# Intra-chunk score product of the HGRN2 mixer: splitting each 128-token chunk's score block into column halves

A Trainium2 kernel in Tile, reviewed for correctness before it was run.

## The reference

~~~python
import jax, jax.numpy as jnp
from jax import lax
import numpy as np
D_MODEL = 1024
BATCH = 1
SEQ = 512
DEPTH = 2
N_MIXERS = 2
N_ATT_LAYERS = (DEPTH + 1) // 2
N_HGRN_LAYERS = DEPTH // 2
FOX_HEADS = 16
FOX_HEAD_DIM = D_MODEL // FOX_HEADS
FOX_Q_BLOCK = 128
HGRN_EXPAND = 128
HGRN_HEADS = D_MODEL // HGRN_EXPAND
HGRN_DK = HGRN_EXPAND
HGRN_DV = D_MODEL // HGRN_HEADS
HGRN_CHUNK = 64
FFN_DIM = 2816
CONV_WIDTH = 3
RMS_EPS = 1e-6
kernel_name = "fox_hgrn2_convffn_hybrid"
def rmsnorm(x, g):
    x32 = x.astype(jnp.float32)
    y = x32 * lax.rsqrt(jnp.mean(x32 * x32, axis=-1, keepdims=True) + RMS_EPS)
    return (y * g.astype(jnp.float32)).astype(x.dtype)
def fox_mixer(h, w_in, b_f, w_out):
    B, S, D = h.shape
    H, hd, QB = FOX_HEADS, FOX_HEAD_DIM, FOX_Q_BLOCK
    nqb = S // QB
    proj = h @ w_in
    q, k, v, fl = jnp.split(proj, [D, 2 * D, 3 * D], axis=-1)
    logf = jax.nn.log_sigmoid((fl + b_f).astype(jnp.float32))
    c = jnp.cumsum(logf, axis=1).transpose(0, 2, 1)
    qb = q.reshape(B, nqb, QB, H, hd).transpose(1, 0, 3, 2, 4)
    k = k.reshape(B, S, H, hd).transpose(0, 2, 1, 3)
    v = v.reshape(B, S, H, hd).transpose(0, 2, 1, 3)
    cqb = c.reshape(B, H, nqb, QB).transpose(2, 0, 1, 3)
    starts = jnp.arange(nqb, dtype=jnp.int32) * QB
    s_pos = jnp.arange(S, dtype=jnp.int32)
    scale = 1.0 / np.sqrt(hd)
    def block(args):
        qi, cqi, st = args
        logits = jnp.einsum('bhqd,bhkd->bhqk', qi, k).astype(jnp.float32) * scale
        logits = logits + (cqi[..., :, None] - c[:, :, None, :])
        t_pos = st + jnp.arange(QB, dtype=jnp.int32)
        logits = jnp.where(s_pos[None, :] <= t_pos[:, None], logits, -jnp.inf)
        p = jax.nn.softmax(logits, axis=-1)
        return jnp.einsum('bhqk,bhkd->bhqd', p.astype(v.dtype), v)
    o = lax.map(block, (qb, cqb, starts))
    o = o.transpose(1, 0, 3, 2, 4).reshape(B, S, D)
    return o @ w_out
def hgrn2_mixer(h, w_in, lb, onorm_g, w_out):
    B, S, D = h.shape
    H, Dk, Dv, C = HGRN_HEADS, HGRN_DK, HGRN_DV, HGRN_CHUNK
    nc = S // C
    proj = h @ w_in
    q, fl, i, g = jnp.split(proj, 4, axis=-1)
    q = jax.nn.silu(q).astype(jnp.float32)
    f = lb + (1.0 - lb) * jax.nn.sigmoid(fl.astype(jnp.float32))
    k = 1.0 - f
    logf = jnp.log(f)
    def to_chunks(t, d):
        return t.reshape(B, nc, C, H, d).transpose(0, 3, 1, 2, 4)
    q, k, logf = to_chunks(q, Dk), to_chunks(k, Dk), to_chunks(logf, Dk)
    iv = to_chunks(i.astype(jnp.float32), Dv)
    b = jnp.cumsum(logf, axis=3)
    b_last = b[..., -1:, :]
    q_dec = q * jnp.exp(b)
    k_inv = k * jnp.exp(-b)
    k_state = k * jnp.exp(b_last - b)
    A = jnp.einsum('bhncd,bhnsd->bhncs', q_dec, k_inv)
    causal = jnp.tril(jnp.ones((C, C), dtype=bool))
    A = jnp.where(causal, A, 0.0)
    o_intra = jnp.einsum('bhncs,bhnsv->bhncv', A, iv)
    U = jnp.einsum('bhnsd,bhnsv->bhndv', k_state, iv)
    decay = jnp.exp(b_last[..., 0, :])
    def step(state, xs):
        dec, u = xs
        return dec[..., None] * state + u, state
    s0 = jnp.zeros((B, H, Dk, Dv), jnp.float32)
    _, s_prev = lax.scan(step, s0, (jnp.moveaxis(decay, 2, 0), jnp.moveaxis(U, 2, 0)))
    s_prev = jnp.moveaxis(s_prev, 0, 2)
    o = o_intra + jnp.einsum('bhncd,bhndv->bhncv', q_dec, s_prev)
    o = o.transpose(0, 2, 3, 1, 4).reshape(B, S, H, Dv)
    o = o * lax.rsqrt(jnp.mean(o * o, axis=-1, keepdims=True) + RMS_EPS)
    o = o * onorm_g.astype(jnp.float32).reshape(H, Dv)
    o = o.reshape(B, S, D).astype(h.dtype) * jax.nn.silu(g)
    return o @ w_out
def conv_ffn(h, w_up, conv_w, conv_b, w_down):
    S = h.shape[1]
    u = h @ w_up
    up = jnp.pad(u, ((0, 0), (CONV_WIDTH - 1, 0), (0, 0)))
    y = conv_b
    for j in range(CONV_WIDTH):
        y = y + conv_w[j] * up[:, j:j + S]
    gate, val = jnp.split(y, 2, axis=-1)
    return (jax.nn.silu(gate) * val) @ w_down
def setup_inputs(seed: int = 0) -> dict:
    key = jax.random.key(seed)
    ks = jax.random.split(key, 16)
    D, F = D_MODEL, FFN_DIM
    nrm = lambda k, shape, s: jax.random.normal(k, shape, jnp.float32) * s
    return {
        "x": nrm(ks[0], (BATCH, SEQ, D), 1.0),
        "att_norm_g": 1.0 + nrm(ks[1], (N_ATT_LAYERS, D), 0.02),
        "att_w_in": nrm(ks[2], (N_ATT_LAYERS, D, 3 * D + FOX_HEADS), D ** -0.5),
        "att_b_f": 3.0 + nrm(ks[3], (N_ATT_LAYERS, FOX_HEADS), 0.5),
        "att_w_out": nrm(ks[4], (N_ATT_LAYERS, D, D), D ** -0.5),
        "hgrn_norm_g": 1.0 + nrm(ks[5], (N_HGRN_LAYERS, D), 0.02),
        "hgrn_w_in": nrm(ks[6], (N_HGRN_LAYERS, D, 4 * D), D ** -0.5),
        "hgrn_lb_logits": nrm(ks[7], (DEPTH, D), 0.1),
        "hgrn_onorm_g": 1.0 + nrm(ks[8], (N_HGRN_LAYERS, D), 0.02),
        "hgrn_w_out": nrm(ks[9], (N_HGRN_LAYERS, D, D), D ** -0.5),
        "ffn_norm_g": 1.0 + nrm(ks[10], (DEPTH, D), 0.02),
        "ffn_w_up": nrm(ks[11], (DEPTH, D, 2 * F), D ** -0.5),
        "ffn_conv_w": nrm(ks[12], (DEPTH, CONV_WIDTH, 2 * F), CONV_WIDTH ** -0.5),
        "ffn_conv_b": nrm(ks[13], (DEPTH, 2 * F), 0.02),
        "ffn_w_down": nrm(ks[14], (DEPTH, F, D), F ** -0.5),
        "final_norm_g": 1.0 + nrm(ks[15], (D,), 0.02),
    }
def reference(x, att_norm_g, att_w_in, att_b_f, att_w_out, hgrn_norm_g, hgrn_w_in,
              hgrn_lb_logits, hgrn_onorm_g, hgrn_w_out, ffn_norm_g, ffn_w_up,
              ffn_conv_w, ffn_conv_b, ffn_w_down, final_norm_g):
    sm = jax.nn.softmax(hgrn_lb_logits.astype(jnp.float32), axis=0)
    lower_bounds = jnp.cumsum(sm, axis=0) - sm[0:1]
    for layer in range(DEPTH):
        j = layer // N_MIXERS
        if layer % N_MIXERS == 0:
            x = x + fox_mixer(rmsnorm(x, att_norm_g[j]), att_w_in[j], att_b_f[j], att_w_out[j])
        else:
            x = x + hgrn2_mixer(rmsnorm(x, hgrn_norm_g[j]), hgrn_w_in[j],
                                lower_bounds[layer], hgrn_onorm_g[j], hgrn_w_out[j])
        x = x + conv_ffn(rmsnorm(x, ffn_norm_g[layer]), ffn_w_up[layer], ffn_conv_w[layer],
                         ffn_conv_b[layer], ffn_w_down[layer])
    return rmsnorm(x, final_norm_g)
_first_inputs = setup_inputs
def setup_inputs(seed=0):
    import zlib
    import numpy as np
    out = dict(_first_inputs(seed))
    spreads = {}
    factors = {}
    for name, (base, spread) in spreads.items():
        noise = np.random.default_rng([zlib.crc32(name.encode()), seed]).standard_normal(out[name].shape)
        drawn = base * np.exp(spread * noise) if base else spread * noise
        out[name] = __import__('jax').numpy.asarray(drawn.astype(out[name].dtype))
    for name, factor in factors.items():
        out[name] = (out[name] * factor).astype(out[name].dtype)
    return out
_narrow_inputs = setup_inputs
def setup_inputs(seed=0):
    out = dict(_narrow_inputs(seed))
    wider = {'att_norm_g': 4.7,
     'hgrn_norm_g': 4.32,
     'hgrn_lb_logits': 9.69,
     'hgrn_onorm_g': 7.0,
     'ffn_norm_g': 3.04,
     'final_norm_g': 3.22}
    for name, times in wider.items():
        mean = out[name].mean()
        out[name] = (mean + times * (out[name] - mean)).astype(out[name].dtype)
    return out
_drawn_inputs = setup_inputs
def setup_inputs(seed=0):
    import zlib
    import numpy as np
    out = dict(_drawn_inputs(seed))
    spreads = {}
    factors = {}
    for name, (base, spread) in spreads.items():
        noise = np.random.default_rng([zlib.crc32(name.encode()), seed]).standard_normal(out[name].shape)
        drawn = base * np.exp(spread * noise) if base else spread * noise
        out[name] = __import__('jax').numpy.asarray(drawn.astype(out[name].dtype))
    for name, factor in factors.items():
        out[name] = (out[name] * factor).astype(out[name].dtype)
    return out
~~~

## The kernel before

This version produced NaN or inf:

~~~text
NonfiniteError: A0_5555 has 350 nonfinite elements, 0.5340576171875%
~~~

~~~python
from contextlib import ExitStack
import concourse.bass as bass
import concourse.tile as tile
from concourse import mybir
from concourse.masks import make_identity
from concourse._compat import with_exitstack
F32 = mybir.dt.float32
F32R = mybir.dt.float32r
U32 = mybir.dt.uint32
AF = mybir.ActivationFunctionType
ALU = mybir.AluOpType
AX = mybir.AxisListType
PSUM = bass.MemoryType.PSUM
P = 128
D = 1024
S = 512
NB = D // P
NT = S // P
HEADS = 16
HD = 64
FFN = 2816
NF = FFN // P
HH = 8
EPS = 1e-6
BIG = -1.0e30
G_ATT, G_HGRN, G_FFN, G_FIN, G_ON, G_LB = 0, 1, 2, 4, 5, 6
OFF = (0, 512, 1024, 896)
@with_exitstack
def trunk(ctx, tc, xT, gains, convs, bf, wqkv, wf, wo, wup, wdn, wh, wi, who, out):
    nc = tc.nc
    V, A, PE, G = nc.vector, nc.scalar, nc.tensor, nc.gpsimd
    cpool = ctx.enter_context(tc.tile_pool(name="cpool", bufs=1))
    wpool = ctx.enter_context(tc.tile_pool(name="wpool", bufs=4))
    xgpool = ctx.enter_context(tc.tile_pool(name="xgpool", bufs=1))
    ps = ctx.enter_context(tc.tile_pool(name="ps", bufs=3, space=PSUM))
    def bank(name):
        return ps.tile([P, S], F32, tag="b", name=name)
    def side(name):
        return ps.tile([P, S], F32, tag="s", name=name)
    def lbank(name):
        return ps.tile([P, S], F32, tag="lg", name=name, bufs=2)
    gn = cpool.tile([P, 8, NB], F32, name="gn")
    ident = cpool.tile([P, P], F32, name="ident")
    make_identity(nc, ident)
    ones = cpool.tile([P, P], F32, name="ones")
    G.memset(ones, 1.0)
    epst = cpool.tile([P, 1], F32, name="epst")
    G.memset(epst, EPS)
    def split(dst_h, dst_l, src):
        A.copy(dst_h, src)
        V.tensor_tensor(dst_l, src, dst_h.bitcast(F32), op=ALU.subtract)
    def chunk(ap, n, name):
        raw = wpool.tile([P, 1024], F32, tag="raw", name=f"raw_{name}", bufs=2)
        nc.sync.dma_start(raw[:, :n], ap)
        h = wpool.tile([P, 1024], F32R, tag="wh", name=f"wh_{name}")
        l = wpool.tile([P, 1024], F32R, tag="wl", name=f"wl_{name}")
        split(h[:, :n], l[:, :n], raw[:, :n])
        return h, l
    def flat(ap):
        return ap.rearrange("p a b -> p (a b)")
    def mm3(o, wh_, wl_, xh_, xl_, first, last):
        PE.matmul(o, wh_, xh_, start=first, stop=False)
        PE.matmul(o, wh_, xl_, start=False, stop=False)
        PE.matmul(o, wl_, xh_, start=False, stop=last)
    def proj(ap, xh, xl, name, kb=NB, bank=bank):
        o = bank(f"pj_{name}")
        for k0 in range(0, kb, 8):
            n = min(8, kb - k0)
            h, l = chunk(flat(ap[:, k0:k0 + n, :]), n * P, f"{name}_{k0}")
            for k in range(n):
                kk = k0 + k
                c = slice(k * P, (k + 1) * P)
                mm3(o, h[:, c], l[:, c], xh[kk], xl[kk], kk == 0, kk == kb - 1)
                yield
        return o
    def early(aps, xh, xl, name, *more):
        os_, ws = [], []
        def block(i, k):
            while xl[k] is None:
                yield
            (h, l), c = ws[i][k // 4], slice(k % 4 * P, (k % 4 + 1) * P)
            mm3(os_[i], h[:, c], l[:, c], xh[k], xl[k], k == 0, k == NB - 1)
            yield
        for i in range(3 + len(more)):
            if i < 3:
                os_.append(bank(f"pj_{name}{i}"))
                w = chunk(flat(aps[i]), 1024, f"{name}{i}")
                ws.append([[t[:, :512] for t in w], [t[:, 512:] for t in w]])
            else:
                bk, free = more[i - 3]
                while not free():
                    yield
                os_.append(bk(f"pj_{name}{i}"))
                raw = wpool.tile([P, 1024], F32, tag="raw", name=f"raw_{name}{i}", bufs=2)
                nc.sync.dma_start(raw, flat(aps[i]))
                w = [[xgpool.tile([P, S], F32R, tag=f"{t}{2 * i - 2 + j}", name=f"w{t}_{name}{i}{j}")
                      for t in ("xh", "xl")] for j in range(2)]
                for j in range(2):
                    split(*w[j], raw[:, j * 512:(j + 1) * 512])
                ws.append(w)
            for k in range(NB - 2):
                yield from block(i, k)
        for k in range(NB - 2, NB):
            for i in range(len(ws)):
                yield from block(i, k)
        return os_
    def finish(gen):
        while True:
            try:
                next(gen)
            except StopIteration as e:
                return e.value
    def conduct(main, *sides):
        value, t, alive = None, 0, True
        todo = [[0, g] for g in sides]
        while alive or todo:
            if alive:
                try:
                    next(main)
                except StopIteration as e:
                    value, alive = e.value, False
            t += 1
            for x in list(todo):
                while True:
                    due = x[0]
                    if not (due() if callable(due) else due <= t):
                        break
                    try:
                        r = next(x[1])
                    except StopIteration:
                        todo.remove(x)
                        break
                    x[0] = r if callable(r) else t + r
        return value
    def lnexp():
        tc.keep_in_program_order(A.preload_act_table_set("natural_log_exp_and_others"))
    class Norm:
        def __init__(self, gi, name):
            self.gi, self.name = gi, name
            self.xh, self.xl, self.acc = [None] * NB, [None] * NB, None
        def block(self, j, xj, sq=True):
            nm = f"{self.name}{j}"
            self.xh[j] = xgpool.tile([P, S], F32R, tag=f"xh{j}", name=f"xh_{nm}")
            self.xl[j] = xgpool.tile([P, S], F32R, tag=f"xl{j}", name=f"xl_{nm}")
            g = gn[:, self.gi, j:j + 1]
            A.activation(self.xh[j], xj, AF.Copy, scale=g)
            V.scalar_tensor_tensor(self.xl[j], xj, g, self.xh[j].bitcast(F32), op0=ALU.mult, op1=ALU.subtract)
            if sq:
                self.square(j, xj)
        def square(self, j, xj):
            nm = f"{self.name}{j}"
            if self.acc is None:
                self.acc = xgpool.tile([P, S], F32, tag="nacc", name=f"nacc_{self.name}", bufs=1)
                A.activation(self.acc, xj, AF.Square)
            else:
                sq = xgpool.tile([P, S], F32, tag="nsq", name=f"nsq_{nm}", bufs=2)
                A.activation(sq, xj, AF.Square)
                V.tensor_add(self.acc, self.acc, sq)
        def finish(self, load=True):
            t = side(f"nss_{self.name}")
            if load is None:
                PE.matmul(t, ones, self.acc, start=True, stop=True)
            else:
                h = xgpool.tile([P, S], F32R, tag="nsq", name=f"nsh_{self.name}", bufs=2)
                l = xgpool.tile([P, S], F32R, tag="nsq", name=f"nsl_{self.name}", bufs=2)
                split(h, l, self.acc)
                PE.matmul(t, onesr, h, start=True, stop=False)
                PE.matmul(t, onesr, l, start=False, stop=True)
            r = xgpool.tile([P, S], F32, tag="rstd", name=f"rstd_{self.name}", bufs=1)
            rsqrt(r, t, 1.0 / D, self.name, load)
            return r
    def rsqrt(r, ssq, scale, name, load=True):
        shp = list(r.shape)
        tag = "nsq" if shp[-1] == S else "rsc"
        y = xgpool.tile(shp, F32, tag=tag, name=f"rsy_{name}", bufs=2)
        if load:
            lnexp()
        A.activation(y, ssq, AF.Ln, scale=scale, bias=epst)
        A.activation(y, y, AF.Exp, scale=-0.5)
        a = xgpool.tile(shp, F32, tag=tag, name=f"rsa_{name}", bufs=2)
        V.tensor_scalar(a, ssq, scale, EPS, op0=ALU.mult, op1=ALU.add)
        V.tensor_mul(r, y, y)
        V.scalar_tensor_tensor(r, a, -0.5, r, op0=ALU.mult, op1=ALU.mult)
        V.scalar_tensor_tensor(r, r, 1.5, y, op0=ALU.add, op1=ALU.mult)
    oscope = ExitStack()
    opool = oscope.enter_context(tc.tile_pool(name="opool", bufs=1, side="right"))
    with tc.tile_pool(name="att", bufs=2, side="right") as ap_:
        def tmp(name, rows=P):
            return ap_.tile([rows, S], F32, tag="tmp", name=name, bufs=3)
        A.preload_act_table_set("natural_log_exp_and_others")
        norm = Norm(G_ATT, "a")
        xin = [opool.tile([P, S], F32, name=f"xin{j}", bufs=1, tag=f"oh{j}") for j in range(NB)]
        wst = [opool.tile([P, S], F32, name=f"wst{j}", bufs=1, tag=f"ol{j}") for j in range(6)]
        wqk = [[wpool.tile([P, 1024], F32R, tag=t, name=f"{t}_qk{w}") for t in ("wh", "wl")] for w in range(2)]
        pieces = ((0, 1), (1, 4), (4, 8))
        nc.sync.dma_start(gn, gains)
        nc.sync.dma_start(xin[0], xT[:, 0])
        for i, (a, b) in enumerate(pieces):
            for w in range(2):
                nc.sync.dma_start(wst[2 * i + w][:, :(b - a) * P], flat(wqkv[w * 8][:, a:b, :]))
            for j in range(max(a, 1), b):
                nc.sync.dma_start(xin[j], xT[:, j])
        oq, ok = bank("pj_q0"), bank("pj_k0")
        for j in range(NB):
            for i, (a, b) in enumerate(pieces):
                if j == a:
                    for w in range(2):
                        c = slice(a * P, b * P)
                        split(wqk[w][0][:, c], wqk[w][1][:, c], wst[2 * i + w][:, :(b - a) * P])
            norm.block(j, xin[j], sq=False)
            c = slice(j * P, (j + 1) * P)
            for o, (h, l) in zip((oq, ok), wqk):
                mm3(o, h[:, c], l[:, c], norm.xh[j], norm.xl[j], j == 0, j == NB - 1)
        xh, xl = norm.xh, norm.xl
        for j in range(NB):
            norm.square(j, xin[j])
        rstd = norm.finish(load=None)
        fraw = opool.tile([P, NB, HEADS], F32, name="fraw", bufs=1, tag="ol6")
        nc.sync.dma_start(fraw, wf)
        fwh = opool.tile([P, NB, HEADS], F32R, name="fwh", bufs=1, tag="ol7")
        fwl = ap_.tile([P, NB, HEADS], F32R, tag="tmp", name="fwl", bufs=3)
        ov = finish(proj(wqkv[16], xh, xl, "v0", bank=lbank))
        split(fwh, fwl, fraw)
        of = side("pj_wf")
        for k in range(NB):
            mm3(of[:HEADS], fwh[:, k], fwl[:, k], xh[k], xl[k], k == 0, k == NB - 1)
        cv = cpool.tile([P, 2, 2 * NF, 4], F32, name="cv")
        nc.gpsimd.dma_start(cv, convs)
        bft = cpool.tile([HEADS, 1], F32, name="bft")
        nc.gpsimd.dma_start(bft, bf)
        identr = cpool.tile([P, P], F32R, name="identr")
        V.tensor_copy(identr, ident)
        onesr = cpool.tile([P, P], F32R, name="onesr")
        V.tensor_copy(onesr, ones)
        st = []
        for i in range(4):
            t = {n: ap_.tile([P, S], F32R, name=f"{n}{i}", bufs=1) for n in ("KX", "QX", "KK", "QQ")}
            for n in ("KX", "QX"):
                G.memset(t[n][64:68].bitcast(F32), 1.0)
            st.append(t)
        maskw = ap_.tile([P, S], F32, name="maskw", bufs=1)
        G.memset(maskw, 0.0)
        G.affine_select(out=maskw[:, 384:512], in_=maskw[:, 384:512], pattern=[[-1, 128]],
                        compare_op=ALU.is_ge, fill=BIG, base=0, channel_multiplier=1)
        vst = []
        for i in range(2):
            vh = ap_.tile([P, NT, 192], F32R, name=f"vh{i}", bufs=1)
            vl = ap_.tile([P, NT, 192], F32R, name=f"vl{i}", bufs=1)
            G.memset(vh[:, :, 64:128].bitcast(F32), 1.0)
            G.memset(vl[:, :, 64:128].bitcast(F32), 0.0)
            vst.append((vh, vl))
        cc = ap_.tile([32 + HEADS, S], F32R, name="cc", bufs=1)
        ch, cl = cc[:HEADS], cc[32:]
        def forget():
            z, e = tmp("fz", HEADS), tmp("fe", HEADS)
            V.tensor_mul(z, of[:HEADS], rstd[:HEADS])
            V.tensor_scalar(z, z, bft, None, op0=ALU.add)
            V.scalar_tensor_tensor(e, z, -1.0, z, op0=ALU.mult, op1=ALU.max)
            A.activation(e, e, AF.Exp, scale=-1.0)
            A.activation(e, e, AF.Ln, bias=1.0)
            V.scalar_tensor_tensor(z, z, 0.0, e, op0=ALU.min, op1=ALU.subtract)
            m8 = tmp("m8", HEADS)
            G.memset(m8, 1.0)
            V.tensor_tensor_scan(e, m8, z, initial=0.0, op0=ALU.mult, op1=ALU.add)
            V.tensor_scalar(ch, e, -8.0, None, op0=ALU.mult)
            V.scalar_tensor_tensor(cl, e, -8.0, ch.bitcast(F32), op0=ALU.mult, op1=ALU.subtract)
        done = {"k": 0, "v": 0, "max": 0, "logits": 0, "out": 0}
        def qk(w, hp, o):
            nm = "qk"[w]
            t32 = tmp(f"{nm}32_{hp}")
            V.tensor_mul(t32, o, rstd)
            th = ap_.tile([P, S], F32R, tag="pth", name=f"{nm}h_{hp}", bufs=1)
            tl = ap_.tile([P, S], F32R, tag="ptl", name=f"{nm}l_{hp}", bufs=1)
            split(th, tl, t32)
            th, tl = th.bitcast(F32), tl.bitcast(F32)
            for e in range(2):
                r = slice(64 * e, 64 * e + 64)
                t = {n: a.bitcast(F32) for n, a in st[2 * (hp % 2) + e].items()}
                if w == 0:
                    nc.sync.dma_start(t["QX"][0:64], th[r])
                    nc.sync.dma_start(t["QQ"][0:64], tl[r])
                    nc.sync.dma_start(t["QQ"][64:128], th[r])
                else:
                    h = 2 * hp + e
                    nc.sync.dma_start(t["KX"][64:66], cc[h:h + 33:32].bitcast(F32))
                    nc.sync.dma_start(t["KX"][0:64], th[r])
                    nc.sync.dma_start(t["KK"][0:64], th[r])
                    nc.sync.dma_start(t["KK"][64:128], tl[r])
            done["k"] += w
        def values(hp, o):
            v32 = tmp(f"v32_{hp}")
            V.tensor_mul(v32, o, rstd)
            vh, vl = vst[hp % 2]
            tp = side(f"vT_{hp}")
            for i in range(NT):
                PE.transpose(tp[:, i * P:(i + 1) * P], v32[:, i * P:(i + 1) * P], ident)
            tpv = tp.rearrange("p (i e d) -> p i e d", e=2, d=64)
            vhv = vh.rearrange("p i (e d) -> p i e d", d=64)[:, :, 0::2, :]
            vlv = vl.rearrange("p i (e d) -> p i e d", d=64)[:, :, 0::2, :]
            A.copy(vhv, tpv)
            V.tensor_tensor(vlv, tpv, vhv.bitcast(F32), op=ALU.subtract)
            done["v"] += 1
        oh, ol = [None] * 8, [None] * 8
        queue = []
        def projections():
            for hp in range(8):
                for w, n in ((2, hp), (0, hp + 1), (1, hp + 1)):
                    if n == 8 or (hp == 0 and w == 2):
                        continue
                    while len(queue) == 3:
                        yield
                    bk = lbank if (hp, w) == (0, 0) else bank
                    o = yield from proj(wqkv[w * 8 + n], xh, xl, f"{'qkv'[w]}{n}", bank=bk)
                    queue.append((w, n, o))
            while queue:
                yield
            return (yield from early(wo, oh, ol, "wo", (side, lambda: done["max"] == 8),
                                         (lbank, lambda: done["logits"] == 8)))
        def operands():
            qk(0, 0, oq)
            forget()
            qk(1, 0, ok)
            values(0, ov)
            for hp in range(8):
                for w, n in ((2, hp), (0, hp + 1), (1, hp + 1)):
                    if n == 8 or (hp == 0 and w == 2):
                        continue
                    yield lambda: queue and done["out"] >= n - 1
                    w_, n_, o = queue.pop(0)
                    if w == 2:
                        values(n, o)
                    else:
                        qk(w, n, o)
        def maxima():
            for hp in range(8):
                yield lambda: done["k"] > hp
                yield 4
                tt = [st[2 * (hp % 2)], st[2 * (hp % 2) + 1]]
                mx = ap_.tile([P, NT, 2], F32, tag="mx", name=f"mx_{hp}")
                for e in range(2):
                    t = tt[e]
                    for i in range(NT):
                        n = P * (i + 1)
                        lp = side(f"mxp_{hp}_{e}_{i}")
                        PE.matmul(lp[:, :n], t["QX"][0:66, i * P:(i + 1) * P], t["KX"][0:66, :n],
                                  start=True, stop=True)
                        V.tensor_tensor_reduce(out=lp[:, :n], in0=lp[:, :n], in1=maskw[:, 512 - n:512], scale=1.0,
                                               scalar=-3.0e38, op0=ALU.add, op1=ALU.max,
                                               accum_out=mx[:, i, e:e + 1])
                        yield 0
                rr = ap_.tile([P, NT, 4], F32R, tag="rr", name=f"rr_{hp}")
                V.tensor_scalar(rr[:, :, 0::2], mx, -1.0, None, op0=ALU.mult)
                V.scalar_tensor_tensor(rr[:, :, 1::2], mx, -1.0, rr[:, :, 0::2].bitcast(F32),
                                       op0=ALU.mult, op1=ALU.subtract)
                yield 2
                rp = side(f"rp_{hp}")
                for i in range(NT):
                    PE.matmul(rp[0:4, i * P:(i + 1) * P], rr[:, i], identr, start=True, stop=True)
                rrow = ap_.tile([4, S], F32R, tag="rrow", name=f"rrow_{hp}", bufs=1)
                V.tensor_copy(rrow, rp[0:4])
                for e in range(2):
                    nc.sync.dma_start(tt[e]["QX"][66:68].bitcast(F32), rrow[2 * e:2 * e + 2].bitcast(F32))
                done["max"] += 1
        def attend():
            for hp in range(8):
                yield lambda: done["max"] > hp and done["v"] > hp
                yield 5
                tt = [st[2 * (hp % 2)], st[2 * (hp % 2) + 1]]
                vh, vl = vst[hp % 2]
                parts = {}
                def logits(key, *blocks):
                    nm = f"{hp}_{key}"
                    lg = lbank(f"lg_{nm}")
                    w = 0
                    for e, j, c in blocks:
                        n = S - P * j
                        reg = lg[:, c:c + n]
                        js = slice(j * P, (j + 1) * P)
                        t = tt[e]
                        PE.matmul(reg, t["KK"][:, js], t["QQ"][:, j * P:], start=True, stop=False)
                        PE.matmul(reg, t["KX"][0:68, js], t["QX"][0:68, j * P:], start=False, stop=True)
                    pt = ap_.tile([P, S], F32, tag="pt", name=f"pt_{nm}", bufs=2)
                    A.activation(pt, lg, AF.Exp, scale=0.125)
                    for e, j, c in blocks:
                        G.affine_select(out=pt[:, c:c + P], in_=pt[:, c:c + P], pattern=[[1, P]],
                                        compare_op=ALU.is_ge, fill=0.0, base=0, channel_multiplier=-1)
                    ph = ap_.tile([P, S], F32R, tag="ph", name=f"ph_{nm}", bufs=3)
                    pl = ap_.tile([P, S], F32R, tag="pl", name=f"pl_{nm}", bufs=3)
                    split(ph, pl, pt)
                    for e, j, c in blocks:
                        parts[e, j] = ph, pl, c
                def weigh(o, e, js):
                    cs = slice(64 * e, 64 * e + P)
                    for j in js:
                        ph, pl, c = parts[e, j]
                        s_ = slice(c, c + S - P * j)
                        oo = o[:, j * P:]
                        PE.matmul(oo, vh[:, j, cs], ph[:, s_], start=j == 0, stop=False)
                        PE.matmul(oo, vl[:, j, cs], ph[:, s_], start=False, stop=False)
                        PE.matmul(oo, vh[:, j, cs], pl[:, s_], start=False, stop=j == 2)
                dn = ap_.tile([P, S], F32, tag="dn", name=f"dn_{hp}", bufs=1)
                o32 = ap_.tile([P, S], F32, tag="o32", name=f"o32_{hp}", bufs=1)
                def evacuate(o, e):
                    a, b = slice(64 * e, 64 * e + 64), slice(64 - 64 * e, 128 - 64 * e)
                    A.copy(dn[a], o[b])
                    A.copy(o32[a], o[a])
                logits("a0", (0, 0, 0))
                yield 3
                logits("a1", (0, 1, 0), (0, 3, 384))
                yield 3
                logits("c", (0, 2, 0), (1, 2, 256))
                yield 3
                oa = side(f"pv_{hp}_0")
                weigh(oa, 0, (0,))
                logits("b0", (1, 0, 0))
                yield 2
                weigh(oa, 0, (1, 3))
                logits("b1", (1, 1, 0), (1, 3, 384))
                done["logits"] += 1
                yield 3
                weigh(oa, 0, (2,))
                evacuate(oa, 0)
                ob = side(f"pv_{hp}_1")
                weigh(ob, 1, (0,))
                yield 2
                weigh(ob, 1, (1, 3, 2))
                evacuate(ob, 1)
                rc = tmp(f"rc_{hp}")
                A.activation(rc, dn, AF.Ln)
                A.activation(rc, rc, AF.Exp, scale=-1.0)
                V.tensor_mul(dn, dn, rc)
                V.scalar_tensor_tensor(rc, dn, 2.0, rc, op0=ALU.subtract, op1=ALU.mult, reverse0=True)
                V.tensor_mul(o32, o32, rc)
                oh[hp] = opool.tile([P, S], F32R, tag=f"oh{hp}", name=f"oh{hp}", bufs=1)
                ol[hp] = opool.tile([P, S], F32R, tag=f"ol{hp}", name=f"ol{hp}", bufs=1)
                split(oh[hp], ol[hp], o32)
                done["out"] += 1
        begun = conduct(projections(), operands(), maxima(), attend())
    xpool = ctx.enter_context(tc.tile_pool(name="xpool", bufs=1))
    norm = Norm(G_FFN, "f0")
    xr = []
    for d in range(NB):
        x = xpool.tile([P, S], F32, name=f"x{d}", bufs=1)
        nc.sync.dma_start(x, xT[:, d])
        xr.append(x)
    for d in range(NB):
        o = begun[d] if d < len(begun) else finish(proj(wo[d], oh, ol, f"wo{d}"))
        V.tensor_add(xr[d], o, xr[d])
        norm.block(d, xr[d])
    oscope.close()
    def ffn(layer, norm, down):
        xh, xl = norm.xh, norm.xl
        with tc.tile_pool(name=f"ffn{layer}", bufs=2, side="right") as fp:
            us = []
            for i in range(4):
                u = fp.tile([P, S + 2], F32, name=f"us{i}", bufs=1)
                G.memset(u[:, 0:2], 0.0)
                us.append(u)
            gh, gl = [], []
            rstd = None
            for f in range(NF):
                ys = []
                for w in range(2):
                    c = w * NF + f
                    o = finish(proj(wup[layer, c], xh, xl, f"up{layer}_{c}"))
                    if rstd is None:
                        rstd = norm.finish(load=layer == 1)
                    u = us[(2 * f + w) % 4]
                    V.tensor_mul(u[:, 2:], o, rstd)
                    k = lambda i: cv[:, layer, c, i:i + 1]
                    y = fp.tile([P, S], F32, tag="y", name=f"y{layer}_{c}", bufs=3)
                    A.activation(y, u[:, 2:], AF.Identity, scale=k(2), bias=k(3))
                    V.scalar_tensor_tensor(y, u[:, 1:S + 1], k(1), y, op0=ALU.mult, op1=ALU.add)
                    V.scalar_tensor_tensor(y, u[:, 0:S], k(0), y, op0=ALU.mult, op1=ALU.add)
                    ys.append(y)
                A.activation(ys[0], ys[0], AF.Silu)
                V.tensor_mul(ys[0], ys[0], ys[1])
                a = fp.tile([P, S], F32R, name=f"gh{f}", bufs=1)
                b = fp.tile([P, S], F32R, name=f"gl{f}", bufs=1)
                split(a, b, ys[0])
                gh.append(a)
                gl.append(b)
            down(gh, gl)
    nh = Norm(G_HGRN, "h")
    def down0(gh, gl):
        for d in range(NB):
            o = finish(proj(wdn[0, d], gh, gl, f"dn0_{d}", kb=NF))
            V.tensor_add(xr[d], o, xr[d])
            nh.block(d, xr[d])
    ffn(0, norm, down0)
    with tc.tile_pool(name="hg", bufs=2, side="right") as hp_:
        xh, xl = nh.xh, nh.xl
        def tmp(name):
            return hp_.tile([P, S], F32, tag="tmp", name=name, bufs=8)
        lb = hp_.tile([P, NB], F32, name="lb", bufs=1)
        oml = hp_.tile([P, NB], F32, name="oml", bufs=1)
        e0 = hp_.tile([P, NB], F32, name="e0", bufs=1)
        e1 = hp_.tile([P, NB], F32, name="e1", bufs=1)
        l0, l1 = gn[:, G_LB], gn[:, G_LB + 1]
        V.tensor_tensor(lb, l0, l1, op=ALU.max)
        V.tensor_sub(e0, l0, lb)
        V.tensor_sub(e1, l1, lb)
        A.activation(e0, e0, AF.Exp)
        A.activation(e1, e1, AF.Exp)
        V.tensor_add(lb, e0, e1)
        V.reciprocal(lb, lb)
        V.tensor_mul(e0, e0, lb)
        V.tensor_mul(e1, e1, lb)
        V.tensor_add(lb, e0, e1)
        V.tensor_sub(lb, lb, e0)
        V.tensor_scalar(oml, lb, -1.0, 1.0, op0=ALU.mult, op1=ALU.add)
        rst = hp_.tile([P, S], F32, name="rst", bufs=1)
        G.memset(rst, 1.0)
        G.memset(rst[:, 0::P], 0.0)
        cm = hp_.tile([P, NT, P], F32, name="cm", bufs=1)
        G.memset(cm, 1.0)
        for i in range(NT):
            G.affine_select(out=cm[:, i], in_=cm[:, i], pattern=[[1, P]], compare_op=ALU.is_ge, fill=0.0,
                            base=0, channel_multiplier=-1)
        ats = []
        for i in range(2):
            t = hp_.tile([P, S], F32, name=f"at{i}", bufs=1)
            G.memset(t, 0.0)
            ats.append(t)
        rcol = hp_.tile([P, NT], F32, name="rcol", bufs=1)
        yh, yl = [None] * HH, [None] * HH
        iv = [None] * 4
        kq = {}
        done = {"core": 0, "out": 0}
        def project_i(c):
            os_ = [bank(f"i{c}_{i}") for i in range(2)]
            for kc in range(2):
                h, l = chunk(flat(wi[c][:, 4 * kc:4 * kc + 4]), 1024, f"wi{c}_{kc}")
                for k in range(4):
                    kk = 4 * kc + k
                    hs, ls = h[:, k * 256:(k + 1) * 256], l[:, k * 256:(k + 1) * 256]
                    for i in range(NT):
                        ts_ = slice(i * P, (i + 1) * P)
                        o = os_[i // 2][:, (i % 2) * 256:(i % 2 + 1) * 256]
                        PE.matmul(o, xh[kk][:, ts_], hs, start=kk == 0 and i % 2 == 0, stop=False,
                                  skip_group_check=True)
                        PE.matmul(o, xh[kk][:, ts_], ls, start=False, stop=False, skip_group_check=True)
                        PE.matmul(o, xl[kk][:, ts_], hs, start=False, stop=kk == NB - 1, skip_group_check=True)
                        if i % 2:
                            yield
            iv[c] = hp_.tile([P, NT, 256], F32, tag="iv", name=f"iv{c}", bufs=2)
            for i in range(NT):
                A.activation(iv[c][:, i], os_[i // 2][:, (i % 2) * 256:(i % 2 + 1) * 256], AF.Copy,
                             scale=rcol[:, i:i + 1])
        def main_hg():
            rstd = None
            for h in range(HH):
                o = yield from proj(wh[8 + h], xh, xl, f"hf{h}")
                if rstd is None:
                    rstd = nh.finish()
                    cp = side("cp")
                    for i in range(NT):
                        PE.matmul(cp[:, 2 * i:2 * i + 2], nh.acc[:, i * P:(i + 1) * P], ones[:, 0:2],
                                  start=True, stop=True)
                    rsqrt(rcol, cp[:, 0:2 * NT:2], 1.0 / D, "col", load=False)
                f = tmp(f"f{h}")
                V.tensor_mul(f, o, rstd)
                A.activation(f, f, AF.Sigmoid)
                V.tensor_scalar(f, f, oml[:, h:h + 1], lb[:, h:h + 1], op0=ALU.mult, op1=ALU.add)
                lf = tmp(f"lf{h}")
                lnexp()
                A.activation(lf, f, AF.Ln)
                V.tensor_scalar(f, f, -1.0, 1.0, op0=ALU.mult, op1=ALU.add)
                b = tmp(f"b{h}")
                V.tensor_tensor_scan(b, rst, lf, initial=0.0, op0=ALU.mult, op1=ALU.add)
                b = b.rearrange("p (a b) -> p a b", b=P)
                s3 = hp_.tile([P, 3, NT], F32, tag="s3", name=f"s3_{h}")
                V.tensor_copy(s3[:, 0], b[:, :, P - 1])
                V.tensor_copy(s3[:, 1], b[:, :, HD - 1])
                V.tensor_sub(s3[:, 2], s3[:, 0], s3[:, 1])
                V.tensor_tensor(b, b, s3[:, 1].unsqueeze(2).broadcast_to([P, NT, P]), op=ALU.subtract)
                A.activation(s3, s3, AF.Exp)
                A.activation(lf, flat(b), AF.Exp, scale=-1.0)
                while done["core"] < h - 1:
                    yield
                k_ = hp_.tile([P, S], F32, tag="k", name=f"k{h}")
                V.tensor_mul(k_, f, lf)
                A.activation(flat(b), flat(b), AF.Exp)
                o = yield from proj(wh[h], xh, xl, f"hq{h}")
                q = hp_.tile([P, S], F32, tag="q", name=f"q{h}")
                V.tensor_mul(q, o, rstd)
                sg = tmp(f"sq{h}")
                A.activation(sg, q, AF.Sigmoid)
                V.tensor_mul(q, q, sg)
                V.tensor_mul(q, q, flat(b))
                o = yield from proj(wh[16 + h], xh, xl, f"hg{h}")
                while done["out"] < h - 1:
                    yield
                g_ = hp_.tile([P, S], F32, tag="g", name=f"g{h}")
                V.tensor_mul(g_, o, rstd)
                sg = tmp(f"sg{h}")
                A.activation(sg, g_, AF.Sigmoid)
                V.tensor_mul(g_, g_, sg)
                if h % 2 == 0:
                    yield from project_i(h // 2)
                kq[h] = k_, q, g_, s3
            return (yield from early(who, yh, yl, "who"))
        def core():
            for h in range(HH):
                yield lambda: h in kq
                k_, q, g_, s3 = kq[h]
                i_ = lambda i: iv[h // 2][:, i, (h % 2) * P:(h % 2 + 1) * P]
                yield 1
                kp = lbank(f"kT{h}")
                for i in range(NT - 1):
                    t_ = slice(i * P, (i + 1) * P)
                    PE.transpose(kp[:, t_], k_[:, t_], ident)
                kt = hp_.tile([P, 3 * P], F32, tag="kt", name=f"kt{h}")
                A.copy(kt, kp[:, :3 * P])
                yield 2
                ap2 = lbank(f"A{h}")
                for i in range(NT):
                    t_ = slice(i * P, (i + 1) * P)
                    PE.matmul(ap2[:, t_], k_[:, t_], q[:, t_], start=True, stop=True)
                at = ats[h % 2]
                V.copy_predicated(at.rearrange("p (a b) -> p a b", b=P), cm.bitcast(U32),
                                  ap2.rearrange("p (a b) -> p a b", b=P))
                up = side(f"U{h}")
                for i in range(NT - 1):
                    t_ = slice(i * P, (i + 1) * P)
                    PE.matmul(up[:, t_], kt[:, t_], i_(i), start=True, stop=True)
                sc = lambda a, i: s3[:, a, i:i + 1]
                sp = None
                sms = []
                for i in range(NT - 1):
                    t_ = slice(i * P, (i + 1) * P)
                    s_ = hp_.tile([P, P], F32, tag="S", name=f"S{h}_{i}")
                    V.tensor_scalar(s_, up[:, t_], sc(2, i), None, op0=ALU.mult)
                    if sp is not None:
                        V.scalar_tensor_tensor(s_, sp, sc(0, i), s_, op0=ALU.mult, op1=ALU.add)
                    m_ = hp_.tile([P, P], F32, tag="Sm", name=f"Sm{h}_{i}", bufs=6)
                    A.activation(m_, s_, AF.Copy, scale=sc(1, i + 1))
                    sms.append(m_)
                    sp = s_
                yield 5
                op = side(f"o{h}")
                for i in range(NT):
                    t_ = slice(i * P, (i + 1) * P)
                    PE.matmul(op[:, t_], at[:, t_], i_(i), start=True, stop=i == 0)
                    if i:
                        PE.matmul(op[:, t_], q[:, t_], sms[i - 1], start=False, stop=True)
                kq[h] = kq[h] + (op,)
                done["core"] += 1
        def outputs():
            for h in range(HH):
                yield lambda: done["core"] > h
                g_, op = kq[h][2], kq[h][4]
                sq = tmp(f"osq{h}")
                A.activation(sq, op, AF.Square)
                ss = hp_.tile([P, NT], F32, tag="oss", name=f"oss{h}")
                V.tensor_reduce(ss, sq.rearrange("p (a b) -> p a b", b=P), axis=AX.X, op=ALU.add)
                ro = hp_.tile([P, NT], F32, tag="oro", name=f"oro{h}")
                rsqrt(ro, ss, 1.0 / P, f"o{h}")
                on = tmp(f"on{h}")
                on = on.rearrange("p (a b) -> p a b", b=P)
                V.tensor_tensor(on, op.rearrange("p (a b) -> p a b", b=P),
                                ro.unsqueeze(2).broadcast_to([P, NT, P]), op=ALU.mult)
                yield 9
                tp = side(f"oT{h}")
                for i in range(NT):
                    PE.transpose(tp[:, i * P:(i + 1) * P], on[:, i], ident)
                V.scalar_tensor_tensor(g_, tp, gn[:, G_ON, h:h + 1], g_, op0=ALU.mult, op1=ALU.mult)
                yh[h] = hp_.tile([P, S], F32R, name=f"yh{h}", bufs=1)
                yl[h] = hp_.tile([P, S], F32R, name=f"yl{h}", bufs=1)
                split(yh[h], yl[h], g_)
                done["out"] += 1
        begun = conduct(main_hg(), core(), outputs())
        norm = Norm(G_FFN + 1, "f1")
        for d in range(NB):
            o = begun[d] if d < len(begun) else finish(proj(who[d], yh, yl, f"who{d}"))
            V.tensor_add(xr[d], o, xr[d])
            norm.block(d, xr[d])
    nf = Norm(G_FIN, "fin")
    def down1(gh, gl):
        H = S // 2
        for d in range(NB - 1):
            o = finish(proj(wdn[1, d], gh, gl, f"dn1_{d}", kb=NF))
            V.tensor_add(xr[d], o, xr[d])
            nf.square(d, xr[d])
            A.activation(xr[d], xr[d], AF.Copy, scale=gn[:, G_FIN, d:d + 1])
        d = NB - 1
        ws = []
        for k0 in range(0, NF, 4):
            n = min(4, NF - k0)
            if k0 % 8 == 0:
                raw = wpool.tile([P, 1024], F32, tag="raw", name=f"raw_dnl{k0}", bufs=2)
                m = min(8, NF - k0)
                nc.sync.dma_start(raw[:, :m * P], flat(wdn[1, d][:, k0:k0 + m, :]))
            h = xgpool.tile([P, S], F32R, tag=f"xh{k0 // 4}", name=f"wh_dnl{k0}")
            l = xgpool.tile([P, S], F32R, tag=f"xl{k0 // 4}", name=f"wl_dnl{k0}")
            a = (k0 % 8) * P
            split(h[:, :n * P], l[:, :n * P], raw[:, a:a + n * P])
            ws.append((h, l))
        lnexp()
        for i in range(2):
            t = slice(i * H, (i + 1) * H)
            o = bank(f"pj_dnl{i}")[:, :H]
            for k in range(NF):
                h, l = ws[k // 4]
                c = slice((k % 4) * P, (k % 4 + 1) * P)
                mm3(o, h[:, c], l[:, c], gh[k][:, t], gl[k][:, t], k == 0, k == NF - 1)
            x = xr[d][:, t]
            V.tensor_add(x, o, x)
            sq = xgpool.tile([P, H], F32, tag="fsq", name=f"fsq{i}", bufs=2)
            A.activation(sq, x, AF.Square)
            A.activation(x, x, AF.Copy, scale=gn[:, G_FIN, d:d + 1])
            s = side(f"fss{i}")[:, :H]
            PE.matmul(s, ones, nf.acc[:, t], start=True, stop=False)
            PE.matmul(s, ones, sq, start=False, stop=True)
            r = xgpool.tile([P, H], F32, tag="frs", name=f"frs{i}", bufs=2)
            rsqrt(r, s, 1.0 / D, f"fin{i}", load=False)
            for q, tag in enumerate(("xl7", "xh6", "xh7", "xl6")):
                y = xgpool.tile([P, 2, H], F32, tag=tag, name=f"y{i}{q}")
                for j in range(2):
                    (G if q == 0 else V).tensor_mul(y[:, j], xr[2 * q + j][:, t], r)
                    if q == 1:
                        nc.sync.dma_start(out[2 + j][:, t], y[:, j])
                if q != 1:
                    (nc.sync if q else nc.scalar).dma_start(out[2 * q:2 * q + 2, :, t].rearrange("b p t -> p b t"), y)
    ffn(1, norm, down1)
def kernel(x, att_norm_g, att_w_in, att_b_f, att_w_out, hgrn_norm_g, hgrn_w_in, hgrn_lb_logits,
           hgrn_onorm_g, hgrn_w_out, ffn_norm_g, ffn_w_up, ffn_conv_w, ffn_conv_b, ffn_w_down, final_norm_g):
    import numpy as np
    import concourse.bacc as bacc
    from concourse.bass_utils import run_bass_kernel_spmd
    def arr(a):
        return np.asarray(a)
    def cols(w):
        k, n = w.shape
        return w.reshape(k // P, P, n // P, P).transpose(2, 1, 0, 3)
    def vec(v):
        return v.reshape(-1, P).T
    w_in, w_h = arr(att_w_in)[0], arr(hgrn_w_in)[0]
    lbl, fg = arr(hgrn_lb_logits), arr(ffn_norm_g)
    cw, cb = arr(ffn_conv_w), arr(ffn_conv_b)
    ins = {
        "xT": arr(x)[0].T.reshape(NB, P, S).transpose(1, 0, 2),
        "gains": np.stack([vec(v) for v in (arr(att_norm_g)[0], arr(hgrn_norm_g)[0], fg[0], fg[1],
                                            arr(final_norm_g), arr(hgrn_onorm_g)[0], lbl[0], lbl[1])], axis=1),
        "convs": np.concatenate([cw, cb[:, None]], axis=1).reshape(2, 4, 2 * NF, P).transpose(3, 0, 2, 1),
        "bf": arr(att_b_f)[0][:, None],
        "wqkv": cols(w_in[:, :3 * D]),
        "wf": w_in[:, 3 * D:].reshape(NB, P, HEADS).transpose(1, 0, 2),
        "wo": cols(arr(att_w_out)[0]),
        "wup": np.stack([cols(w) for w in arr(ffn_w_up)]),
        "wdn": np.stack([cols(w) for w in arr(ffn_w_down)]),
        "wh": cols(np.concatenate([w_h[:, :2 * D], w_h[:, 3 * D:]], axis=1)),
        "wi": w_h[:, 2 * D:3 * D].reshape(NB, P, 4, 256).transpose(2, 1, 0, 3),
        "who": cols(arr(hgrn_w_out)[0]),
    }
    nc = bacc.Bacc("TRN2", target_bir_lowering=False, num_devices=1)
    arrays, args = {}, []
    for name, a in ins.items():
        a = np.ascontiguousarray(a)
        arrays[f"in_{name}"] = a
        args.append(nc.dram_tensor(f"in_{name}", a.shape, mybir.dt.from_np(a.dtype), kind="ExternalInput").ap())
    args.append(nc.dram_tensor("out_y", (NB, P, S), F32, kind="ExternalOutput").ap())
    with tile.TileContext(nc) as tc:
        trunk(tc, *args)
    r = run_bass_kernel_spmd(nc, [arrays], core_ids=[0])
    y = r.results[0]["out_y"]
    return np.ascontiguousarray(y.reshape(D, S).T)[None]
~~~

## The change

The HGRN2 core works on chunks of 128 tokens with decays centred on token 63. The score product for late keys against early queries therefore reaches the exponential of the whole chunk's decay and overflows, although the causal mask discards it. The change computes each chunk in two column halves. Queries 64 to 127 use all 128 keys, and queries 0 to 63 use the first 64 keys, repeated over both partition halves so that the whole bank is still written with finite numbers.

~~~diff
--- before.py
+++ after.py
@@ -614,10 +614,13 @@
                 A.copy(kt, kp[:, :3 * P])
                 yield 2
                 ap2 = lbank(f"A{h}")
                 for i in range(NT):
-                    t_ = slice(i * P, (i + 1) * P)
-                    PE.matmul(ap2[:, t_], k_[:, t_], q[:, t_], start=True, stop=True)
+                    t_, a_, b_ = (slice(i * P + a, i * P + b) for a, b in ((0, P), (0, HD), (HD, P)))
+                    PE.matmul(ap2[:, b_], k_[:, t_], q[:, b_], start=True, stop=True)
+                    PE.matmul(ap2[:, a_].rearrange("p (c m) -> p c m", c=1),
+                              k_[:, a_].unsqueeze(1).broadcast_to([P, 2, HD]),
+                              q[:, a_].rearrange("p (c m) -> p c m", c=1), start=True, stop=True)
                 at = ats[h % 2]
                 V.copy_predicated(at.rearrange("p (a b) -> p a b", b=P), cm.bitcast(U32),
                                   ap2.rearrange("p (a b) -> p a b", b=P))
                 up = side(f"U{h}")
~~~

## The check

The check is the build for the chip, then a run in the instruction-level simulator with its race detector on. The run must end, and the outputs must be finite and agree with the reference within bounds. The ways it can end:

A. it passes
B. a data race: two accesses to the same memory (SBUF, PSUM or DRAM) that nothing orders, a PSUM bank conflict among them
C. a semaphore race: a wait that different increments can meet, or an increment or clear that is not ordered with a wait and can change what the wait sees
D. deadlock or hang: instructions wait on each other for ever, whether the build finds the cycle, the simulator stops, or the run times out
E. NaN or inf turns up in an output or on the way
F. wrong values: finite, but they differ from the reference by more than the check allows
G. a read of memory that was never written or still holds another tile's data, or an access out of bounds
H. the build refuses the kernel: no space, an operand or instruction that the hardware rules do not allow, or a check of the builder such as low-precision accumulation
I. the chip stops the program with an error

## The review, before the run

**Source of the overflow.** `b` is centred by `s3[:, 1]`, the cumulative log decay at token 63. So `k_` carries exp(b63-b_s) and `q` carries exp(b_t-b63), and the score at (s, t) carries exp(b_t-b_s). Only s>t grows. The old block let s-t reach 127. The 350 bad elements out of 128x512 fit a total decay near 110 over 128 steps, against the fp32 limit of about 88.7.

**After the split.**
- Columns `b_` (t in 64..127) take all keys. Keys below 64 give factors at most 1. Keys 64..127 span at most 63 steps, about 55 by the same rate.
- Columns `a_` (t in 0..63) take keys 0..63 only, with the same 63-step bound.
- The reference forms exp(-b) over 64-token chunks. An infinity there would reach the causal diagonal, so a finite reference bounds the same growth here.
- The factors `lf` and exp(b) span at most 64 steps and were finite already.

**Coverage of the bank.** `copy_predicated` reads all 128 partitions by 512 columns of `ap2`. The `b_` product writes 128 partitions by 64 columns. The `a_` product has stationary width 2*64=128, so it writes 128 partitions by the other 64 columns. Four chunks cover 512 columns, and nothing is left unwritten.

**Duplicated rows.** Partitions 64..127 of the `a_` columns hold the scores of keys 0..63. `cm` keeps t-s>=0, which is false everywhere in that quadrant. Those positions of `at` keep the zero from `G.memset(t, 0.0)`, since `copy_predicated` never writes them in any head. The kept values are the same dot products as before.

**PSUM bits.** Each of the eight matmuls is a closed group (`start=True, stop=True`). As the Trainium skill's page "PSUM — Partial Sum Buffer" states, a starting matmul clears bits over the bank but leaves the data. No later matmul accumulates into `ap2`, so the clearing is harmless. The `rp` matmuls in `maxima` use one bank the same way.

**Ordering and slots.** `ap2` still comes from `lbank` with two slots, written by the tensor engine and read by one vector instruction. The tiles of `k_` and `q` are unchanged, with one more reader each per chunk on the same engine. No yield, `done` counter or tile was added, so the slot pattern that built before is unchanged. The framework places the waits.

**Python.** The generator expression unpacks three slices: (0,128), (0,64) and (64,128), offset by `i * P`. Its `a` and `b` are local to it.

**Code downstream of A0.** The old run stopped here, so later stages deserve a look.
- `up` is bounded by roughly e^55 times a short sum, then scaled by exp(b_last-b63).
- `sms` carries exp(b63) of the next chunk, matching the exp(b_t-b63) in `q`.
- The recurrence uses `sc(0, i)` for the full chunk decay. The algebra is right for chunks of 128.
- `op` closes each accumulation on its own columns before the next chunk starts.
- The rsqrt has epsilon inside the logarithm, so it cannot see zero.

**Least trusted place.** The stationary operand `k_[:, a_].unsqueeze(1).broadcast_to([P, 2, HD])` is the only 3-D stationary operand in the kernel, and it has a step of zero. Its shape is [128,2,64] against a moving operand of [128,1,64] and an output of [128,1,64]. A builder that compares middle dimensions, or takes the width from the last dimension, would refuse it or compute 64 rows. The hardware form allows it: the Trainium skill's page "SBUF — State Buffer" describes an operand as a start address with step/count pairs, partitions coming from dim 0 alone. Dim 0 here steps one row. The width of 128 and the 64 output columns are within limits. Giving the other two operands a unit middle dimension looks like a match for the builder's rank rule.

Chances: A 0.69, B 0.02, C 0.01, D 0.02, E 0.05, F 0.05, G 0.02, H 0.13, I 0.01.

Forecast: A

## The result

The version was refused by the build.

~~~text
AssertionError: matmul: the stationary operand (lhsT) lowers to [[512, 128], [0, 2], [1, 64]], which must be a [K, M] pattern with exactly one free dimension (got 3 dims including the partition dim); slice or rearrange lhsT so its free dims merge (the compiler back end: "RHS AP can only have one free dimension")
  line 767, in kernel: trunk(tc, *args)
  line 675, in trunk: begun = conduct(main_hg(), core(), outputs())
  line 129, in conduct: r = next(x[1])
  line 620, in core: PE.matmul(ap2[:, a_].rearrange("p (c m) -> p c m", c=1),
~~~

## The repair

A later version passed the same check. Against the failing version:

~~~diff
--- before.py
+++ after.py
@@ -522,6 +522,11 @@
             t = hp_.tile([P, S], F32, name=f"at{i}", bufs=1)
             G.memset(t, 0.0)
             ats.append(t)
+        kzs = []
+        for i in range(2):
+            t = hp_.tile([P, S], F32, name=f"kz{i}", bufs=1)
+            G.memset(t, 0.0)
+            kzs.append(t)
         rcol = hp_.tile([P, NT], F32, name="rcol", bufs=1)
         yh, yl = [None] * HH, [None] * HH
         iv = [None] * 4
@@ -604,6 +609,9 @@
             for h in range(HH):
                 yield lambda: h in kq
                 k_, q, g_, s3 = kq[h]
+                kz = kzs[h % 2]
+                G.tensor_copy(kz.rearrange("p (a b) -> p a b", b=P)[:, :, 0:HD],
+                              k_.rearrange("p (a b) -> p a b", b=P)[:, :, 0:HD])
                 i_ = lambda i: iv[h // 2][:, i, (h % 2) * P:(h % 2 + 1) * P]
                 yield 1
                 kp = lbank(f"kT{h}")
@@ -617,9 +625,7 @@
                 for i in range(NT):
                     t_, a_, b_ = (slice(i * P + a, i * P + b) for a, b in ((0, P), (0, HD), (HD, P)))
                     PE.matmul(ap2[:, b_], k_[:, t_], q[:, b_], start=True, stop=True)
-                    PE.matmul(ap2[:, a_].rearrange("p (c m) -> p c m", c=1),
-                              k_[:, a_].unsqueeze(1).broadcast_to([P, 2, HD]),
-                              q[:, a_].rearrange("p (c m) -> p c m", c=1), start=True, stop=True)
+                    PE.matmul(ap2[:, a_], kz[:, t_], q[:, a_], start=True, stop=True)
                 at = ats[h % 2]
                 V.copy_predicated(at.rearrange("p (a b) -> p a b", b=P), cm.bitcast(U32),
                                   ap2.rearrange("p (a b) -> p a b", b=P))
~~~

## Which parts matter

Each of these was run through the same check:

- only the part of the repair at lines 525 to 525 (from `rcol = hp_.tile([P, NT], F32, name="rcol", bufs=1)`) of the failing version: was refused by the build, as before
- the repair without its part at lines 620 to 622 (from `PE.matmul(ap2[:, a_].rearrange("p (c m) -> p c m", c=1),`) of the failing version: was refused by the build, as before

## Why

**The fault.** The change gave the second score product a stationary operand with two free dimensions:

`k_[:, a_].unsqueeze(1).broadcast_to([P, 2, HD])`

`k_` is a `[P, S]` tile, so its row is 512 elements. The slice `a_` takes 64 of them, and the broadcast puts a dimension of count 2 and step 0 in front. The tool prints exactly this: `[[512, 128], [0, 2], [1, 64]]`. The first pair is the partition dimension and the other two are free dimensions.

The builder requires a stationary operand that is "a [K, M] pattern with exactly one free dimension". Two free dimensions with counts above 1 merge into one only when the outer step equals the inner count times the inner step. Here that product is 64 and the outer step is 0. A repeat of the same 64 columns cannot be written as one step and one count, so nothing merges and the assertion fires.

The steps and counts depend on neither `h` nor `i`. The call therefore fails the first time it is reached, at `h = 0`, `i = 0`, while `conduct` advances `core`. The line above it in the same trip, `PE.matmul(ap2[:, b_], k_[:, t_], q[:, b_], start=True, stop=True)`, had already been accepted, since `k_[:, t_]` has one free dimension of 128. The build stopped here and no instruction was simulated.

**The repair.** The deciding line is `PE.matmul(ap2[:, a_], kz[:, t_], q[:, a_], start=True, stop=True)`. Its stationary operand is 128 adjacent columns of a `[P, S]` tile, so it has one free dimension. The repair without this part was refused as before, so this part is necessary. The allocation of `kzs` alone was also refused as before, because the broadcast call was still there.

The other two parts supply the tile and the data that the new line reads. `kzs` holds two tiles zeroed once. `G.tensor_copy` writes only columns 0 to 63 of each 128-column chunk, so columns 64 to 127 stay zero in every head. The product still writes all 128 partitions of the `a_` columns. Partitions 64 to 127 receive zeros, provided `q` is finite, where the refused version would have put a second copy of the scores of keys 0 to 63. `cm` is false throughout that quadrant, so `copy_predicated` discards it either way.

Without the copy, `kz` would be all zero and every kept score in the `a_` columns would be lost. Without the allocation, the name `kzs` would be undefined. Neither combination was run.

This is a cure and not a way round the check: an operand that gives the same kept scores is laid out in memory as a plain pattern. The complete repair passed, so the split into column halves, with zeros in the discarded quadrant, gave finite values within the check's bounds.

**What is not settled.** The refused version never ran, so whether its duplicated rows would have given the right result is not run. The unit middle dimensions on `q` and on `ap2` were not judged separately, because the message names only the stationary operand.

## On a chip

The build refuses the kernel, so no program for the chip comes out of it, and the message attributes the one-free-dimension rule to the compiler back end. What the silicon would do with this zero-step stationary operand is not shown by any run or skill page.

## The review in hindsight

The review pointed at the right operand under "Least trusted place" and even said a builder might refuse it, yet it gave H 0.13 and forecast A. The step that went wrong is "The hardware form allows it", which rested on the general start-address and step/count form of an SBUF operand. That form covers operands in general. Whether a matmul's stationary operand may use more than one free dimension was assumed from it.

A later sentence of that paragraph, that the unit middle dimensions look like "a match for the builder's rank rule", took the author's shapes as evidence that the call was legal. The refusals it imagined, over middle dimensions or width, were also not the real one, which was the count of free dimensions.

The code offered a warning. The review itself noted this was "the only 3-D stationary operand in the kernel": `rr[:, i]`, `vh[:, j, cs]`, `fwh[:, k]` and `at[:, t_]` all reduce to one free dimension. The pattern's outer step of 0 against the needed 64 could be worked out on paper.

The overflow arithmetic, the bank coverage and the mask argument agree with the later version that passed, which keeps the same split.

## What to carry to other kernels

When a change gives a matmul a reshaped or broadcast stationary operand, write out its lowered step/count pairs. For a plain matmul such as this one the free dimensions must merge into one, and a zero-step repeat of several adjacent columns never does. The general form of an SBUF operand is not the rule for this one. If a repeated or padded block is needed there, materialise it in a tile and pass a plain slice, as the passing version does with `kz`.
